# A change to a kernel

A Trainium2 kernel in Tile for eight cores. Each change is traced through the code before it is run; then its result is given, and at the end why.

## The inputs

From the reference program:

~~~python
D_MODEL = 1024
BATCH = 1
SEQ = 512
DEPTH = 2
GRID_W = 64
CTX_LEN = 256
ROPE_DIM = 64
ROPE_BASE = 10000.0
EPS = 1e-6
HG_HEADS = 4
HG_DIM = 128
HG_W = HG_HEADS * HG_DIM
MLA_HEADS = 4
MLA_NOPE = 128
MLA_ROPE = ROPE_DIM
MLA_V = 128
MLA_Q_RANK = 384
MLA_KV_RANK = 256
DA_HEADS = 4
DA_DIM = ROPE_DIM
DA_V = 2 * DA_DIM
RT_HEADS = 4
RT_K = ROPE_DIM
RT_V = 128
MLP_HIDDEN = 4 * D_MODEL
CHUNK = 64
Q_BLOCK = 128
ADA_STD = 0.5
N_EVEN = (DEPTH + 1) // 2
N_ODD = DEPTH // 2
A_SPLITS = (HG_W, HG_W, HG_W, HG_W, HG_W, MLA_Q_RANK, MLA_KV_RANK, MLA_ROPE)
C_SPLITS = (DA_HEADS * 2 * DA_DIM, DA_HEADS * 2 * DA_DIM, DA_HEADS * DA_V,
            RT_HEADS * RT_K, RT_HEADS * RT_K, RT_HEADS * RT_V, RT_HEADS * RT_V)
A_IN = sum(A_SPLITS)
C_IN = sum(C_SPLITS)
MIX_W = HG_W + MLA_HEADS * MLA_V
kernel_name = "hybrid_hgrn2_mla_diffattn_retnet_dit"
~~~

The reference program's inputs, by name, type and shape, before any split over the cores:

~~~text
x: bfloat16 [1, 512, 1024]
c: bfloat16 [1, 1024]
ctx: bfloat16 [1, 256, 1024]
c_ctx: bfloat16 [1024]
ada_w: bfloat16 [2, 1024, 6144]
ada_b: bfloat16 [2, 6144]
norm_w: bfloat16 [2, 2, 1024]
w_o: bfloat16 [2, 1024, 1024]
mlp_w1: bfloat16 [2, 1024, 4096]
mlp_w2: bfloat16 [2, 4096, 1024]
a_w_in: bfloat16 [1, 1024, 3264]
hg_lb: bfloat16 [1, 2, 512]
hg_norm: bfloat16 [1, 128]
mla_q_norm: bfloat16 [1, 384]
mla_kv_norm: bfloat16 [1, 256]
mla_w_uq: bfloat16 [1, 384, 768]
mla_w_ukv: bfloat16 [1, 256, 1024]
mla_qk_q: bfloat16 [1, 192]
mla_qk_k: bfloat16 [1, 192]
c_w_in: bfloat16 [1, 1024, 3072]
da_lambda: bfloat16 [1, 4, 64]
da_qk_q: bfloat16 [1, 64]
da_qk_k: bfloat16 [1, 64]
da_subln: bfloat16 [1, 128]
rt_decay: bfloat16 [1, 2, 4]
rt_norm: bfloat16 [1, 128]
~~~

## The kernel

This version passes the check below. Parts that the changes do not touch are left out, as marked.

~~~python
import math
import numpy as np
import ml_dtypes
import concourse.bass as bass
from concourse import mybir
BF = mybir.dt.bfloat16
F32 = mybir.dt.float32
F16 = mybir.dt.float16
ACT = mybir.ActivationFunctionType
ALU = mybir.AluOpType
AX = mybir.AxisListType
ALL = ("core_a", "core_b", "hbm")
GROUPS = [list(range(8))]
# ... lines 14 to 22 left out
def _tables():
    t = np.arange(128)
    lv = [64, 32, 16, 8, 4, 2, 1]
    M = np.zeros((128, 8, 128), np.float32)
    K = np.zeros((128, 8, 128), np.float32)
    for i, H in enumerate(lv):
# ... lines 29 to 40 left out
    TKr = TK.copy()
# ... lines 42 to 53 left out
    rope = np.zeros((128, 2, 6, 64), np.float32)
    for s, c in enumerate(NAT):
        if c < 2:
            rope[:, 0, s] = 1.0
        else:
            rope[:, 0, s] = cos[(c - 2) * 128:(c - 1) * 128]
            rope[:, 1, s] = sin[(c - 2) * 128:(c - 1) * 128]
    dist = np.zeros((2, 128, 6, 2, 128), np.float32)
    for d in range(2):
        for s, c in enumerate(NAT):
# ... lines 64 to 67 left out
    return mall, k2, rope.reshape(128, 768), dist.reshape(2, 128, 1536).astype(np.float16)
def kernel(tc, ins, outs):
    nc = tc.nc
    V, S, PE, G, SP = nc.vector, nc.scalar, nc.tensor, nc.gpsimd, nc.sync
# ... lines 72 to 84 left out
    h_v, d_v = ps_v // 2, ps_v % 2
    from contextlib import ExitStack
    with ExitStack() as es:
# ... lines 88 to 92 left out
        def T(shape, dt, name, tag=None):
            return sb.tile(shape, dt, name=name, tag=tag or name)
        def M(shape, dt, name, tag=None):
            return cur[0].tile(shape, dt, name=name, tag=tag or name)
        def X(shape, dt, tag, bufs=None):
            return cur[1].tile(shape, dt, name=tag, tag=tag, **({"bufs": bufs} if bufs else {}))
        def W(shape, dt, tag, bufs=None):
            return wk.tile(shape, dt, name=tag, tag=tag, **({"bufs": bufs} if bufs else {}))
        def PA(dt=F32):
            return psa.tile([128, 512 if dt == F32 else 1024], dt, name="pa", tag="pa")
        def PB(dt=F32):
            return psb.tile([128, 1024 if dt == F32 else 2048], dt, name="pb", tag="pb")
# ... lines 105 to 116 left out
        def load_ada(l, s, eng):
            pp = ps_sp if eng is SP else ps_act
            eng.dma_start(out=ada[l][s], in_=ins["ada_w"][l].rearrange("(k p) n -> p k n", p=128)[:, :, bass.ds(pp * 128 + s * 1024, 128)])
        xr = [T([128, 2, 1024], BF, f"xr{p}", f"R4{p}") for p in range(3)]
        xin = ins["x"][0].rearrange("(a b p) f -> b p a f", b=2, p=128)
        S.dma_start(out=rows[0:8, :], in_=ins["c"][0].rearrange("(k p) -> k p", p=128))
        S.dma_start(out=rows[8:16, :], in_=ins["c_ctx"][:].rearrange("(k p) -> k p", p=128))
        S.dma_start(out=idb[:], in_=t_idb[:])
        S.dma_start(out=rows[16:20, :], in_=ins["norm_w"][:].rearrange("a b f -> (a b) f"))
        load_ada(0, 1, SP)
        load_ada(0, 0, SP)
        SP.dma_start(out=rows[20:32, :], in_=ins["ada_b"][:].rearrange("l (s f) -> (l s) f", f=1024)[:, bass.ds(ps_sp * 128, 128)])
        SP.dma_start(out=xr[0][:], in_=ins["ctx"][0].rearrange("(c p) f -> p c f", p=128))
        SP.dma_start(out=xr[1][:], in_=xin[0])
        SP.dma_start(out=xr[2][:], in_=xin[1])
        awin = ins["a_w_in"][0].rearrange("(k p) n -> p k n", p=128)
        w_lat = T([128, 8, 128], BF, "w_lat", "wb")
        w_hg = T([128, 8, 512], BF, "w_hg", "wa")
        SP.dma_start(out=idf[:], in_=t_idf[:])
        def in_weights(src):
            for dst, off in ((w_lat[:], lat_off), (w_hg[:, :, 0:128], 512 + d_sp * 512 + h_sp * 128),
                             (w_hg[:, :, 128:256], 1536 + h_sp * 128), (w_hg[:, :, 256:384], h_sp * 128), (w_hg[:, :, 384:512], 2048 + h_sp * 128)):
                V.tensor_copy(dst[:, 0, 0:1], src)
                SP.dma_start(out=dst, in_=awin[:, :, bass.ds(off, 128)])
# ... lines 141 to 148 left out
        gn = M([128, 2, 192], BF, "gn")
        rope = T([128, 2, 6, 64], F32, "rope")
        def second_loads():
# ... lines 152 to 156 left out
            SP.dma_start(out=mM[:], in_=t_m[bass.ds(d_sp, 1)].rearrange("a p f -> p (a f)"))
            SP.dma_start(out=mK[:].rearrange("p a b -> p (a b)"), in_=t_k[bass.ds(d_sp, 1)].rearrange("a p f -> p (a f)"))
            SP.dma_start(out=wukv[:], in_=ins["mla_w_ukv"][0].rearrange("(k p) n -> p k n", p=128)[:, :, bass.ds(h_sp * 256, 256)])
            SP.dma_start(out=wuq[:], in_=ins["mla_w_uq"][0].rearrange("(k p) n -> p k n", p=128)[:, :, bass.ds(h_sp * 192, 192)])
            SP.dma_start(out=gn[:, 0, :], in_=ins["mla_qk_q"][0].partition_broadcast(128))
            SP.dma_start(out=gn[:, 1, :], in_=ins["mla_qk_k"][0].partition_broadcast(128))
            SP.dma_start(out=rope[:].rearrange("p a b c -> p (a b c)"), in_=t_rope[:])
# ... lines 164 to 181 left out
        def late_loads():
            load_layer(0, T)
            SP.dma_start(out=distt_s[:], in_=t_dist[bass.ds(d_sp, 1)].rearrange("a p f -> p (a f)"))
            SP.dma_start(out=lamr[:].rearrange("p a b -> p (a b)"), in_=ins["da_lambda"][0].rearrange("a b -> (a b)").partition_broadcast(128))
            SP.dma_start(out=decr[:], in_=ins["rt_decay"][0][:, bass.ds(h_sp, 1)].rearrange("a b -> (a b)").partition_broadcast(128))
            cwin = ins["c_w_in"][0].rearrange("(k p) n -> p k n", p=128)
            SP.dma_start(out=w_ckv[:, :, 0:128], in_=cwin[:, :, bass.ds(512 + h_sp * 128, 128)])
            SP.dma_start(out=w_ckv[:, :, 128:192], in_=cwin[:, :, bass.ds(1792 + h_sp * 64, 64)])
            SP.dma_start(out=w_ckv[:, :, 192:320], in_=cwin[:, :, bass.ds(1024 + h_sp * 128, 128)])
            SP.dma_start(out=w_ckv[:, :, 320:448], in_=cwin[:, :, bass.ds(2048 + h_sp * 128, 128)])
            SP.dma_start(out=w_cq[:, :, 0:128], in_=cwin[:, :, bass.ds(h_sp * 128, 128)])
            SP.dma_start(out=w_cq[:, :, 128:192], in_=cwin[:, :, bass.ds(1536 + h_sp * 64, 64)])
            SP.dma_start(out=w_cg[:], in_=cwin[:, :, bass.ds(2560 + h_sp * 128, 128)])
# ... lines 195 to 201 left out
        def rstd(o, i, n):
            S.activation(o, i, ACT.Ln, bias=epsc[:], scale=1.0 / n)
            S.activation(o, o, ACT.Exp, scale=-0.5)
        def times_sigmoid(o, x, n):
            e = W([128, n], F32, "silu_e")
            S.activation(e[:], x, ACT.Exp, scale=-1.0)
            S.activation(e[:], e[:], ACT.Ln, bias=1.0)
            S.activation(e[:], e[:], ACT.Exp, scale=-1.0)
            V.tensor_tensor(o, x, e[:], ALU.mult)
        def silu(o, src, n):
            t = W([128, n], F32, "silu_t")
            V.tensor_scalar(t[:], src, -80.0, None, ALU.max)
            times_sigmoid(o, t[:], n)
        group = {}
        def open_group(bufs, n):
# ... lines 217 to 231 stand in the diff
            bcast_all(dst, src, f"R p {ax} -> S p R {ax}")
        def a2a(dst, src):
            n = len(src.shape) - 2
            ax = " ".join("abcd"[:n])
            bcast_all(dst, src, f"R p S {ax} -> S p R {ax}", rearr=True)
        pr = PA(BF)
        PE.transpose(pr[:, 0:64], rows[:], idb[0:64, 0:64])
        cols = T([128, 64], F32, "cols")
        V.tensor_copy(cols[:], pr[:, 0:64])
# ... lines 241 to 247 left out
        def mod_raw(l, ss):
            pm = PA()
            for s in ss:
                for k in range(8):
                    PE.matmul(pm[:, 2 * s:2 * s + 2], lhsT=ada[l][s][:, k, :], rhs=scT[:].rearrange("p (v k) -> p k v", v=2)[:, k, :], start=k == 0, stop=k == 7)
            a, b = ss[0], ss[-1] + 1
            V.tensor_tensor(mod[l][:, a:b, :], pm[:, 2 * a:2 * b].rearrange("p (s v) -> p s v", v=2),
                            cols[:, 20 + 6 * l + a:20 + 6 * l + b].unsqueeze(2).to_broadcast([128, b - a, 2]), ALU.add)
        def mod_derive(l, ss):
            if 5 in ss:
                V.tensor_scalar(g2x[l][:], mod[l][:, 5, :], 16.0, None, ALU.mult)
            for i in range(2):
                if 3 * i + 1 in ss:
                    V.tensor_scalar(amul[l][:, i, :], mod[l][:, 3 * i + 1, :], 1.0, cols[:, 16 + 2 * l + i:17 + 2 * l + i], ALU.add, ALU.mult)
        def modulation(l, ss):
            mod_raw(l, ss)
            mod_derive(l, ss)
        def stream_ada1(s):
            t = T([128, 8, 128], BF, f"ada1_{s}", f"adas{s % 2}")
            ada[1][s] = t[:]
            load_ada(1, s, SP)
            mod_raw(1, [s])
            mod_derive(1, [s])
        g2x = [T([128, 2], F32, f"g2x{l}") for l in range(2)]
        modg = T([128, 8, 4], F32, "modg")
        open_group([modg[:]], 1)
        modulation(0, [0, 1])
# ... lines 275 to 282 stand in the diff
            gens, active = list(gens), []
            while gens or active:
                while gens and len(active) < width:
                    active.append(gens.pop(0))
                for g in list(active):
                    try:
                        next(g)
                    except StopIteration:
                        active.remove(g)
        xo = [T([128, 256], F32, f"xo{p}") for p in range(3)]
        xT = [T([128, 8, 256], BF, f"xT{p}", f"R3{p}") for p in range(3)]
        XH = [T([128, 8, 256], F16, f"XH{p}", f"R1{p}") for p in range(3)]
        rs0 = M([128, 6], F32, "rs0")
        Rb = M([128, 768], F32, "Rb")
        for p in range(3):
# ... lines 298 to 300 left out
            for hf in range(2):
                px = PA(BF)
# ... lines 303 to 305 left out
                V.tensor_copy(xT[p][:, 4 * hf:4 * hf + 4, :].rearrange("p a b -> p (a b)"), px[:])
            V.tensor_copy(xo[p][:], xT[p][:, bass.ds(ps_v, 1), :].rearrange("p a b -> p (a b)"))
        rstd(rs0[:], rs0[:], 1024)
        for p in range(3):
            pR = PA()
            for c in range(2):
                PE.matmul(pR[:, c * 128:c * 128 + 128], lhsT=rs0[:, 2 * p + c:2 * p + c + 1].to_broadcast([128, 128]), rhs=idf[:], start=True, stop=True)
            S.copy(Rb[:, p * 256:p * 256 + 256], pR[:, 0:256])
        whl = [W([128, 2, 8, 128], F16, "w2s") for v in range(2)]
        def lat_weights(v):
            for k in range(8):
                S.activation(whl[v][:, 0, k, :], w_lat[:, k, :], ACT.Copy, scale=modg[:, k, v:v + 1])
                V.scalar_tensor_tensor(whl[v][:, 1, k, :], w_lat[:, k, :], modg[:, k, v:v + 1], whl[v][:, 0, k, :], ALU.mult, ALU.subtract)
# ... lines 319 to 344 stand in the diff
        V.tensor_scalar(sub_s[:], cols2[:, 7:8], 1.0 - lam_init, None, ALU.mult)
        latg = M([128, 1], F32, "latg")
        V.tensor_copy(latg[:], cols2[:, bass.ds(lat_gi, 1)])
        blg = M([128, 2], F32, "blg")
        V.tensor_scalar(blg[:], bcol[:, 0, :], latg[:], None, ALU.mult)
        def silu_b(o, src, R, i, v, n):
            t = W([128, n], F32, "silu_t")
            V.tensor_tensor(t[:], src, R, ALU.mult)
            V.tensor_scalar(t[:], t[:], bcol[:, i, v:v + 1], -80.0, ALU.add, ALU.max)
            yield
            times_sigmoid(o, t[:], n)
        def stat_send(p, xoa, sgt):
            sq = W([128, 256], BF, "nsq", 2)
            S.activation(sq[:], xoa, ACT.Square)
            pq = PA()
            for c in range(2):
                PE.matmul(pq[:, c:c + 1], lhsT=sq[:, c * 128:c * 128 + 128], rhs=ones_c[:], start=True, stop=True)
# ... lines 362 to 369 stand in the diff
            pR = PA()
            for c in range(2):
                PE.matmul(pR[:, c * 128:c * 128 + 128], lhsT=tot[:, c:c + 1].to_broadcast([128, 128]), rhs=idf[:], start=True, stop=True)
            xn = W([128, 256], F32, "nxn", 3)
            V.tensor_tensor(xn[:], pR[:, 0:256], xoa, ALU.mult)
            return xn
        def norm_out(xn, l, i, p, hdst):
# ... lines 377 to 384 stand in the diff
            for b in range(2):
                for a in range(2):
                    o = a * 32 + b * 16
# ... lines 388 to 399 stand in the diff
        orx = [M([128, 8, 128], F16, f"orx{p}") for p in range(3)]
        open_group([t[:] for t in LH + LL + LSQ + orx], 12)
        qT = M([128, 768], F16, "hqT")
        kT = M([128, 768], F16, "hkT")
        kN = M([128, 6, 128], F16, "hkN")
        gN = M([128, 6, 128], F16, "hgN")
        vN = M([128, 6, 128], F16, "hvN")
        gT = M([128, 3, 256], F16, "hgT")
        def lat_lane(p):
            v = 1 if p == 0 else 0
            pl = PA()
            for i in range(2):
                for k in range(8):
                    PE.matmul(pl[:, 0:256], lhsT=whl[v][:, i, k, :], rhs=xT[p][:, k, :], start=i + k == 0, stop=i * k == 7)
            t = X([128, 256], F32, "kk2")
            V.tensor_tensor(t[:], pl[:, 0:256], Rb[:, p * 256:p * 256 + 256], ALU.mult)
            yield
            sq = W([128, 256], BF, "nsq", 2)
            S.activation(sq[:], t[:], ACT.Square, bias=bcol[:, 0, v:v + 1])
# ... lines 419 to 434 stand in the diff
            for c in range(2):
                pz = PA()
                for k in range(8):
                    PE.matmul(pz[:, 0:256], lhsT=XH[p][:, k, c * 128:c * 128 + 128], rhs=w_hg[:, k, 0:256], start=k == 0, stop=k == 7)
                r = rs0[:, 2 * p + c:2 * p + c + 1]
                V.scalar_tensor_tensor(zt[:, c, :], pz[:, 0:128], r, bzv[:, v, 0:128], ALU.mult, ALU.add)
                V.scalar_tensor_tensor(vN[:, 2 * p + c, :], pz[:, 128:256], r, bzv[:, v, 128:256], ALU.mult, ALU.add)
            yield
# ... lines 443 to 446 left out
            S.activation(az[:], az[:], ACT.Exp, scale=-1.0)
# ... lines 448 to 450 left out
            yield
# ... lines 452 to 454 left out
            yield
            pk = PA(F16)
            for c in range(2):
                PE.transpose(pk[:, c * 128:c * 128 + 128], kN[:, 2 * p + c, :], idh[:])
            S.copy(kT[:, p * 256:p * 256 + 256], pk[:, 0:256])
        def hgq_lane(p):
            v = 1 if p == 0 else 0
            pq = PA()
            for k in range(8):
                PE.matmul(pq[:, 0:256], lhsT=w_hg[:, k, 256:384], rhs=XH[p][:, k, :], start=k == 0, stop=k == 7)
            yield from silu_b(qT[:, p * 256:p * 256 + 256], pq[:, 0:256], Rb[:, p * 256:p * 256 + 256], 1, v, 256)
        def gate_lane(p):
            v = 1 if p == 0 else 0
            pg = PA()
            for k in range(8):
                PE.matmul(pg[:, 0:256], lhsT=w_hg[:, k, 384:512], rhs=XH[p][:, k, :], start=k == 0, stop=k == 7)
            yield from silu_b(gT[:, p, :], pg[:, 0:256], Rb[:, p * 256:p * 256 + 256], 2, v, 256)
# ... lines 472 to 475 left out
        def hgc_lane(p):
            s0, sl = 2 * p, slice(2 * p, 2 * p + 2)
            ex = W([128, 2, 8, 128], F16, "w2s")
            for c in range(2):
                pe = PB()
                for b in range(2):
                    PE.matmul(pe[:, b * 512:b * 512 + 512], lhsT=gN[:, s0 + c, :], rhs=mM[:, b * 512:b * 512 + 512], start=True, stop=True)
                S.activation(ex[:, c].rearrange("p a b -> p (a b)"), pe[:], ACT.Exp)
            pt = PA()
            for c in range(2):
                PE.matmul(pt[:, c * 128:c * 128 + 128], lhsT=mM[:, 1024:1152], rhs=gN[:, s0 + c, :], start=True, stop=True)
                PE.matmul(pt[:, 256 + c:257 + c], lhsT=gN[:, s0 + c, :], rhs=mM[:, 1152:1153], start=True, stop=True)
            et = X([128, 2, 128], F16, "et", 2)
            S.activation(et[:].rearrange("p a b -> p (a b)"), pt[:, 0:256], ACT.Exp)
            S.activation(DEC[:, sl], pt[:, 256:258], ACT.Exp)
            yield
            q2 = qT[:, s0 * 128:s0 * 128 + 256].rearrange("p (c t) -> p c t", c=2)
            k2_ = kT[:, s0 * 128:s0 * 128 + 256].rearrange("p (c t) -> p c t", c=2)
            qd = X([128, 2, 7, 128], F16, "qd", 2)
            kh = X([128, 2, 128], F16, "kh", 2)
            for c in range(2):
                V.tensor_tensor(qd[:, c], ex[:, c, 0:7, :], q2[:, c].unsqueeze(1).to_broadcast([128, 7, 128]), ALU.mult)
                V.tensor_tensor(ex[:, c, 0:7, :], ex[:, c, 0:7, :], k2_[:, c].unsqueeze(1).to_broadcast([128, 7, 128]), ALU.mult)
            V.tensor_tensor(kh[:], et[:], kN[:, sl, :], ALU.mult)
            V.tensor_tensor(QH[:, sl, :], ex[:, :, 7, :], q2, ALU.mult)
            yield
            AMp[p] = T([128, 2, 8, 128], F16, f"AM{p}", f"R3{p}")
            for c in range(2):
                pc = PB()
                for l in range(8):
                    lt, rt = (ex[:, c, l, :], qd[:, c, l, :]) if l < 7 else (k2_[:, c], q2[:, c])
                    PE.matmul(pc[:, l * 128:l * 128 + 128], lhsT=lt, rhs=rt, start=True, stop=True)
                V.tensor_tensor(AMp[p][:, c].rearrange("p a b -> p (a b)"), pc[:], mK[:].rearrange("p a b -> p (a b)"), ALU.mult)
            pv = PA()
            for c in range(2):
                PE.matmul(pv[:, c * 128:c * 128 + 128], lhsT=kh[:, c, :], rhs=vN[:, s0 + c, :], start=True, stop=True)
            S.copy(KV[:, sl, :].rearrange("p a b -> p (a b)"), pv[:, 0:256])
        SIN = M([128, 6, 128], F16, "SIN")
        state = [None]
        def hg_states(i0, i1):
# ... lines 516 to 520 left out
            for i in range(i0, i1):
                st = state[0]
                a, b = A_[i], B_[i]
                idx = d_v * (b - a) + a if b >= a else a - d_v * (a - b)
                V.tensor_copy(SIN[:, bass.ds(idx, 1), :].rearrange("p a b -> p (a b)"), st[:])
                if i < 5:
                    state[0] = X([128, 128], F32, "st")
                    V.scalar_tensor_tensor(state[0][:], st[:], DEC[:, bass.ds(idx, 1)], KV[:, bass.ds(idx, 1), :].rearrange("p a b -> p (a b)"), ALU.mult, ALU.add)
        YG = [None] * 3
        Y = [T([128, 2, 128], F16, f"Y{p}") for p in range(3)]
        def hg_send(p):
            po = PA()
            for c in range(2):
                s = 2 * p + c
                o = po[:, c * 128:c * 128 + 128]
                for l in range(8):
                    PE.matmul(o, lhsT=vN[:, s, :], rhs=AMp[p][:, c, l, :], start=l == 0, stop=False)
                PE.matmul(o, lhsT=SIN[:, s, :], rhs=QH[:, s, :], start=False, stop=True)
            ox = W([128, 4, 2, 128], F16, "hid")
            po_ = po[:, 0:256].rearrange("p (a b) -> p a b", a=2)
            V.tensor_copy(ox[:, 0], po_)
# ... lines 542 to 549 stand in the diff
            sq = X([128, 128], BF, "osq")
            S.activation(sq[:], of[:], ACT.Square)
            yield
            pn = PA()
            PE.matmul(pn[:, 0:128], lhsT=ones_m[:], rhs=sq[:], start=True, stop=True)
            R = X([128, 128], F32, "oR")
            rstd(R[:], pn[:, 0:128], 128)
            yield
            V.scalar_tensor_tensor(of[:], of[:], cols2[:, 6:7], R[:], ALU.mult, ALU.mult)
            V.tensor_tensor(Y[p][:, 0, :], of[:], gT[:, p, bass.ds(d_v * 128, 128)], ALU.mult)
        def rope_apply(dst, x, tc_, ts_, n, w, tag):
            t2 = X([128, n, w], F32, tag + "2")
            V.tensor_tensor(dst, x, tc_, ALU.mult)
            xs = x.rearrange("p n (a b c) -> p n a b c", b=2, c=16)
            t2s = t2[:].rearrange("p n (a b c) -> p n a b c", b=2, c=16)
            tss = ts_.rearrange("p n (a b c) -> p n a b c", b=2, c=16)
            for b in range(2):
                V.tensor_tensor(t2s[:, :, :, b, :], xs[:, :, :, 1 - b, :], tss[:, :, :, b, :], ALU.mult)
            V.tensor_tensor(dst, dst, t2[:], ALU.add)
        LT = M([128, 6, 2], F32, "LT")
        LTo = M([128, 3], F32, "LTo")
        mkT = M([128, 2, 768], F16, "mkT")
        mkR = M([128, 768], F16, "mkR")
        mkL = M([64, 768], F16, "mkL")
# ... lines 574 to 579 stand in the diff
            V.tensor_scalar(LT[:, sl, 0], LT[:, sl, 0], 256.0 / 384.0, None, ALU.mult)
            rstd(LT[:, sl, :], LT[:, sl, :], 256)
            pk = PB()
            for c in range(2):
                lc = slice(c * 128, c * 128 + 128)
                o = pk[:, c * 512:c * 512 + 512]
                for i, L in enumerate((LH[p], LL[p])):
                    for k in range(2):
                        PE.matmul(o[:, 0:256], lhsT=L[:, 3 + k, lc], rhs=wukv[:, k, :], start=i + k == 0, stop=i + k == 2)
                for i, L in enumerate((LH[p], LL[p])):
                    PE.matmul(o[:, 256:320], lhsT=L[64:128, 5, lc], rhs=idh[64:128, 64:128], start=i == 0, stop=i == 1)
            kv = X([128, 2, 320], F32, "kvs")
            S.copy(kv[:], pk[:].rearrange("p (c n) -> p c n", c=2)[:, :, 0:320])
            sk = LT[:, sl, 1]
            yield
# ... lines 595 to 602 left out
            rope_apply(rr[:], kv[:, :, 256:320], mk_c[:, sl, :], mk_s[:, sl, :], 2, 64, "kr")
            yield
# ... lines 605 to 607 left out
            for c in range(2):
                S.activation(mV[:, 2 * p + c, :], kv[:, c, 128:256], ACT.Copy, scale=sk[:, c:c + 1])
            yield
            V.tensor_tensor(s2[:, :, 1], s2[:, :, 0], sk, ALU.mult)
            kf = X([128, 2, 192], F32, "kkf")
            for c in range(2):
                V.scalar_tensor_tensor(kf[:, c, 0:128], kv[:, c, 0:128], s2[:, c, 1:2], gn[:, 1, 0:128], ALU.mult, ALU.mult)
            V.tensor_tensor(kf[:, :, 128:192], rr[:], s2[:, :, 0].unsqueeze(2).to_broadcast([128, 2, 64]), ALU.mult)
            kk = X([128, 2, 2, 192], F16, "kk")
            S.copy(kk[:, :, 0, :], kf[:])
            k2_ = X([128, 2, 128], F16, "kk2")
            S.copy(k2_[:].rearrange("p n (a b) -> p n a b", a=2), kf[:, :, 128:192].unsqueeze(2).to_broadcast([128, 2, 2, 64]))
            yield
            V.tensor_tensor(kk[:, :, 1, :], kf[:], kk[:, :, 0, :], ALU.subtract)
            pt = PA(F16)
# ... lines 623 to 628 left out
            S.copy(mkT[:, :, cs], pt[:, 0:512].rearrange("p (a b) -> p a b", a=2))
            S.copy(mkR[:, cs], pt[:, 512:768])
            S.copy(mkL[:, cs], pt[0:64, 768:1024])
        def mq_lane():
            V.tensor_copy(LTo[:].unsqueeze(2), LT[:, :, 0].rearrange("p (a b) -> p a b", b=2)[:, :, bass.ds(d_v, 1)])
            qs = X([128, 3, 192], F32, "kvs")
            for p in range(3):
                LO = X([128, 2, 3, 128], F16, "LO", 1)
                for i, L in enumerate((LH[p], LL[p])):
                    S.copy(LO[:, i], L[:, 0:3, bass.ds(d_a * 128, 128)])
                pq = PA()
                for i in range(2):
                    for k in range(3):
                        PE.matmul(pq[:, 0:192], lhsT=LO[:, i, k, :], rhs=wuq[:, k, :], start=i + k == 0, stop=i + k == 3)
                V.tensor_copy(qs[:, p, :], pq[:, 0:192])
                yield
            s2 = X([128, 2, 3], F32, "qs2")
            for p in range(3):
                j_ = X([128, 192], F32, "ksq", 1)
                S.activation(j_[:], qs[:, p, :], ACT.Square, accum_out=s2[:, 0, p:p + 1])
            rr = X([128, 3, 64], F32, "krq", 1)
            rope_apply(rr[:], qs[:, :, 128:192], mq_c[:], mq_s[:], 3, 64, "kr")
            yield
            V.tensor_tensor(s2[:, 0], s2[:, 0], LTo[:], ALU.mult)
            V.tensor_tensor(s2[:, 0], s2[:, 0], LTo[:], ALU.mult)
            rstd(s2[:, 0], s2[:, 0], 192)
            yield
            V.tensor_tensor(s2[:, 1], s2[:, 0], LTo[:], ALU.mult)
            kf = X([128, 3, 192], F32, "kkf")
            for p in range(3):
                V.scalar_tensor_tensor(kf[:, p, 0:128], qs[:, p, 0:128], s2[:, 1, p:p + 1], gn[:, 0, 0:128], ALU.mult, ALU.mult)
            V.tensor_tensor(kf[:, :, 128:192], rr[:], s2[:, 1].unsqueeze(2).to_broadcast([128, 3, 64]), ALU.mult)
            kk = X([128, 3, 3, 128], F16, "kk")
            S.copy(kk[:, :, 0, :], kf[:, :, 0:128])
            S.copy(kk[:, :, 2, 0:64], kf[:, :, 128:192])
            yield
            V.tensor_tensor(kk[:, :, 1, :], kf[:, :, 0:128], kk[:, :, 0, :], ALU.subtract)
            V.tensor_tensor(kk[:, :, 2, 64:128], kf[:, :, 128:192], kk[:, :, 2, 0:64], ALU.subtract)
            pt = PB(F16)
            for p in range(3):
                for i in range(3):
                    PE.transpose(pt[:, (p * 3 + i) * 128:(p * 3 + i) * 128 + 128], kk[:, p, i, :], idh[:])
            S.copy(mqA[:].rearrange("p a b c -> p (a b c)"), pt[:, 0:1152])
        smbufs = [2]
        def softmax(ps, n, scale):
            m = X([128, 1], F32, "smm", 4)
            V.tensor_reduce(m[:], ps[:, 0:n], AX.X, ALU.max)
            V.tensor_scalar(m[:], m[:], -scale, None, ALU.mult)
            P = X([128, 768], F16, "qd", smbufs[0])
            r = X([128, 1], F32, "smr", 4)
            S.activation(P[:, 0:n], ps[:, 0:n], ACT.Exp, bias=m[:], scale=scale, accum_out=r[:])
            V.reciprocal(r[:], r[:])
            return P, r
        def pv(po, P, ns, vt):
            pt = PA(F16)
# ... lines 684 to 690 left out
        def att_lane(p):
            n = 256 if p == 0 else 768
            ps = PB()
            for a in range(0, n, 512):
                b = min(n, a + 512)
                terms = [(mqA[:, p, 0, :], mkT[:, 0, a:b]), (mqA[:, p, 0, :], mkT[:, 1, a:b]), (mqA[:, p, 1, :], mkT[:, 0, a:b]),
                         (mqA[:, p, 2, :], mkR[:, a:b]), (mqA[0:64, p, 2, :], mkL[:, a:b])]
                for i, (lt, rt) in enumerate(terms):
                    PE.matmul(ps[:, a:b], lhsT=lt, rhs=rt, start=i == 0, stop=i == 4)
            P, r = softmax(ps, n, msc)
            yield
            S.activation(P[:, 0:n], P[:, 0:n], ACT.Copy, scale=r[:])
            yield
# ... lines 704 to 716 stand in the diff
        YG = [T([128, 8, 2, 128], F16, f"YG{p}", f"R1{p}") for p in range(3)]
        Hm = [T([128, 8, 256], F16, f"Hm{p}", f"R2{p}") for p in range(3)]
        RV = [T([128, 8, 256], F16, f"RV{p}", f"R3{p}") for p in range(3)]
        H1 = [T([128, 8, 256], F16, f"H1{p}", f"R4{p}") for p in range(3)]
        nsg = [T([128, 8, 2], F32, f"nsg{i}") for i in range(6)]
        open_group([t[:] for t in YG + Hm + RV + H1 + nsg], 18)
# ... lines 723 to 734 stand in the diff
                PE.matmul(po[:, 0:256], lhsT=wo[l][:, k, :], rhs=yv[:, k % 4, :, k // 4, :], start=k == 0, stop=k == 7)
            V.scalar_tensor_tensor(xo[p][:], po[:, 0:256], mod[l][:, 2, v:v + 1], xo[p][:], ALU.mult, ALU.add)
# ... lines 737 to 742 stand in the diff
                for mm in range(2):
                    mt = 2 * m + mm
                    for k in range(8):
                        PE.matmul(ph[:, mm * 256:mm * 256 + 256], lhsT=w1[l][:, k, mt * 128:mt * 128 + 128], rhs=H2[:, k, :], start=k == 0, stop=k == 7)
                rl = W([128, 512], F16, "rl")
                S.activation(rl[:], ph[:], ACT.Relu, scale=0.25)
                V.tensor_tensor(hid[:, 2 * m:2 * m + 2, :].rearrange("p a b -> p (a b)"), rl[:], rl[:], ALU.mult)
            if l == 0:
                load_next(p, hid)
            src = W([128, 8, 256], F16, "w2s")
            for f in range(4):
                pf = PA()
                for ff in range(2):
                    ft = 2 * f + ff
                    for k in range(4):
                        PE.matmul(pf[:, ff * 256:ff * 256 + 256], lhsT=w2[l][:, k, ft * 128:ft * 128 + 128], rhs=hid[:, k, :], start=k == 0, stop=k == 3)
                dst = src[:, 2 * f:2 * f + 2, :].rearrange("p a b -> p (a b)")
                if f % 2:
# ... lines 761 to 768 stand in the diff
            V.scalar_tensor_tensor(xo[p][:], pr_[:, 0:256], g2x[l][:, v:v + 1], xo[p][:], ALU.mult, ALU.add)
        def layer0_tail(p):
            yield from proj_mlp(0, p, YG[p], Hm[p], RV[p], nsg[p])
            xn = yield from stat_send(p, xo[p][:], nsg[3 + p])
            norm_out(xn, 1, 0, p, H1[p])
        mx = ExitStack()
        smbufs[0] = 4
        cur[0] = mx.enter_context(tc.sbuf_pool(name="m1", bufs=1))
        cur[1] = mx.enter_context(tc.sbuf_pool(name="x1", bufs=2))
        wos[1], w1s[1], w2s_[1] = M([128, 8, 128], BF, "wo1"), M([128, 8, 512], BF, "w1_1"), M([128, 4, 1024], BF, "w2_1")
        def load_next(p, src):
            t, name = ((wos, "w_o"), (w1s, "mlp_w1"), (w2s_, "mlp_w2"))[p]
            V.tensor_copy(t[1][:, 0, 0:1], src[:, 0, 0:1])
            SP.dma_start(out=t[1][:], in_=ins[name][1].rearrange("(k p) n -> p k n", p=128))
        def interleave(gens, order):
            for i in order:
                next(gens[i], None)
        tails = [layer0_tail(p) for p in range(3)]
        interleave(tails, [0, 1, 0, 2, 1, 0, 2, 1, 0, 2])
        interleave(tails, [0, 1, 1, 2, 2])
        close_group()
# ... lines 790 to 804 stand in the diff
        V.tensor_reduce(lamv[:], lp[:], AX.X, ALU.add)
        S.activation(lamv[:], lamv[:], ACT.Exp)
        nlam = M([128, 1], F32, "nlam")
        V.tensor_tensor(nlam[:], lamv[:, 1:2], lamv[:, 0:1], ALU.subtract)
        V.tensor_scalar(nlam[:], nlam[:], lam_init, None, ALU.subtract)
        lg = M([128, 2], F32, "lg")
        l1 = M([128, 2], F32, "l1")
        S.activation(l1[:], decr[:], ACT.Abs)
        S.activation(l1[:], l1[:], ACT.Exp, scale=-1.0)
# ... lines 814 to 821 left out
        for s in range(6):
            e1 = W([128, 256], F32, "silu_e")
            e2 = W([128, 256], F32, "silu_t")
            if s < 2:
                S.activation(e1[:], dv_[:, s, :], ACT.Exp, scale=lg[:, 0:1])
                S.activation(e2[:], dv_[:, s, :], ACT.Exp, scale=nlg[:], bias=c768[:])
            else:
                for e, sg, op, col in ((e1, 1.0, ALU.is_ge, 0), (e2, -1.0, ALU.is_le, 1)):
                    t0 = W([128, 256], F32, "nxn", 3)
                    V.tensor_scalar(t0[:], dv_[:, s, :], sg, 0.0, ALU.mult, ALU.max)
                    S.activation(t0[:], t0[:], ACT.Exp, scale=lg[:, col:col + 1])
# ... lines 833 to 841 left out
        def qk_side(x, n, tc_, ts_, dstT, dstR, tag):
# ... lines 843 to 849 left out
            rope_apply(t[:], x, tc_, ts_, n, 192, tag + "r")
            kk = X([128, n, 192], F16, tag + "kk")
            V.tensor_tensor(kk[:].rearrange("p n (a b) -> p n a b", a=3), t[:].rearrange("p n (a b) -> p n a b", a=3),
                            rs[:].unsqueeze(3).to_broadcast([128, n, 3, 64]), ALU.mult)
            pt = PA(F16)
            for c in range(n):
                PE.transpose(pt[:, c * 128:c * 128 + 128], kk[:, c, 0:128], idh[:])
                PE.transpose(pt[0:64, 256 + c * 128:384 + c * 128], kk[:, c, 128:192], idh[:])
# ... lines 858 to 863 stand in the diff
                    PE.matmul(pk[:, c * 512:c * 512 + 448], lhsT=H1[p][:, k, c * 128:c * 128 + 128], rhs=w_ckv[:, k, :], start=k == 0, stop=k == 7)
            kv = pk[:].rearrange("p (c n) -> p c n", c=2)
            S.copy(cV[:, 2 * p:2 * p + 2, :], kv[:, :, 192:448])
            qk_side(kv[:, :, 0:192], 2, ck_c[:, 2 * p:2 * p + 2, :], ck_s[:, 2 * p:2 * p + 2, :],
                    dkT[:, p * 256:p * 256 + 256], rkT[:, p * 256:p * 256 + 256], "ck")
            if p:
                V.tensor_copy(Ho[:, :, p - 1, :], H1[p][:, :, bass.ds(d_v * 128, 128)])
                pq = PA()
                for k in range(8):
                    PE.matmul(pq[:, 0:192], lhsT=Ho[:, k, p - 1, :], rhs=w_cq[:, k, :], start=k == 0, stop=k == 7)
                qk_side(pq[:, 0:192].unsqueeze(1), 1, cq_c[:, p - 1:p, :], cq_s[:, p - 1:p, :], dqT[:, p - 1, :], rqT[:, p - 1, :], "cq")
        pg = PA()
# ... lines 876 to 878 left out
        Y1 = [M([128, 2, 128], F16, f"Y1{q}") for q in range(2)]
        YH = [T([128, 8, 2, 128], F16, f"YH{q}", f"R1{q}") for q in range(2)]
        Hm1 = [T([128, 8, 256], F16, f"Hn{q}", f"R2{q}") for q in range(2)]
        RV1 = [T([128, 8, 256], F16, f"RW{q}", f"R3{q}") for q in range(2)]
        fg = [T([128, 8, 2, 128], BF, f"fg{q}", f"R4{q}") for q in range(2)]
        nsg1 = [T([128, 8, 2], F32, f"nsh{i}") for i in range(2)]
        open_group([t[:] for t in YH + Hm1 + RV1 + fg + nsg1], 10)
        AR = M([128, 6, 256], F16, "AR")
        for s2 in range(3):
            pr_ = PA()
# ... lines 889 to 892 left out
        pro = PA()
        for s in range(6):
            PE.matmul(pro[:, 0:256], lhsT=cV[:, s, 128:256], rhs=AR[:, s, :], start=s == 0, stop=s == 5)
        def head_norm(dst, src, n, gcol, gate, tag):
            sq = X([128, n], BF, tag + "q")
            S.activation(sq[:], src, ACT.Square)
            pn = PA()
# ... lines 900 to 902 left out
            if gate is not None:
                V.tensor_tensor(R[:], R[:], gate, ALU.mult)
            V.scalar_tensor_tensor(dst, src, gcol, R[:], ALU.mult, ALU.mult)
        yr = M([128, 256], F16, "yr")
        head_norm(yr[:], pro[:, 0:256], 256, cols2[:, 8:9], rg[:].rearrange("p a b -> p (a b)"), "rn")
        for q in range(2):
            Ps = []
            for c in range(2):
                ps = PB()
                for a, b in ((0, 512), (512, 768)):
                    PE.matmul(ps[:, a:b], lhsT=dqT[64 * c:64 * c + 64, q, :], rhs=dkT[64 * c:64 * c + 64, a:b], start=True, stop=True)
                Ps.append(softmax(ps, 768, 0.125))
            (P0, r0), (P1, r1) = Ps
            V.tensor_tensor(r1[:], r1[:], nlam[:], ALU.mult)
            V.tensor_scalar(P0[:], P0[:], r0[:], None, ALU.mult)
            V.scalar_tensor_tensor(P0[:], P1[:], r1[:], P0[:], ALU.mult, ALU.add)
            po = PA()
# ... lines 920 to 926 stand in the diff
            xb = W([128, 256], F16, "xb")
            V.tensor_copy(xb[:], xo[p][:])
            pt = PA(F16)
            for c in range(2):
# ... lines 931 to 937 stand in the diff
        interleave([layer1_tail(q) for q in range(2)], [0, 1, 0, 1, 0, 1, 0, 1])
        close_group()
        mx.close()
~~~

## The check

Each version is built for the chip and then run in the instruction-level simulator with its race detector on. The run must end, and the outputs must be finite and agree with the reference within bounds. A version can fail by a data race, a semaphore race, a deadlock, NaN or inf, wrong values, a read of memory that it has not written, or a refusal by the build. The simulator fills memory that was never written with NaN and refuses most reads of bytes that still belong to an earlier tile. Tile gives a tile its slot at its first write; tiles of one tag take their slots in the order in which the code first writes them, while other ready work may be reordered; a deadlock over slots is found when the kernel is built. The race detector takes semaphore waits and drains, with what follows from them, as order. Queue order serves between TensorE's matmuls and transposes, except in the row-tile case below; on another engine it does not order a compute instruction's write after an earlier compute instruction's read, whatever the distance. It also counts as data races, when nothing orders them, two engines on one PSUM bank and 32-partition quadrant, reads included; two matmuls from different row tiles of one tiling mode into one bank and quadrant; and two Pool instructions in which different Q7 cores both read or both write the same 16 partitions, the cores being counted from each operand's start partition. A wait on an engine's compute instruction covers its earlier compute instructions. Most reads of SBUF or PSUM bytes last written under another tensor's name are refused, padding included.

## Change 1, to the kernel above

~~~diff
--- before.py
+++ after.py
@@ -217,15 +217,26 @@
             group["cm"] = tc.collective(replica_groups=GROUPS, shared_outs=bufs, sems=n)
             group["cc"] = group["cm"].__enter__()
             group["i"] = 0
+            group["open"] = []
+        def arrive(dst):
+            for e in list(group["open"]):
+                if e[0] is dst:
+                    e[1].wait_inc(e[2], e[3], acquire=[dst[:]], expected_ns=e[4])
+                    group["open"].remove(e)
         def close_group():
+            for e in list(group["open"]):
+                arrive(e[0])
             group["cm"].__exit__(None, None, None)
-        def bcast_all(dst, src, pat, rearr=False):
-            cc = group["cc"]
+        def bcast_all(tile, src, pat, rearr=False):
+            cc, dst = group["cc"], tile[:]
             r = cc.sems[group["i"]]
             group["i"] += 1
             kw = {"rearrange": pat} if rearr else {"repeat": pat}
             inc = cc.remote_dma_broadcast_einops(dst, src, remote_sem=r, **kw)
-            cc.wait_inc(r, inc, acquire=[dst])
+            n = 1
+            for d in dst.shape:
+                n *= d
+            group["open"].append((tile, cc, r, inc, 1500 + n * 2 // 330))
         def ag(dst, src):
             n = len(src.shape) - 1
             ax = " ".join("abcd"[:n])
@@ -275,8 +286,9 @@
         mods = T([128, 4], F32, "mods")
         V.tensor_copy(mods[:, 0:2], amul[0][:, 0, :])
         V.tensor_copy(mods[:, 2:4], mod[0][:, 0, :])
-        ag(modg[:], mods[:])
+        ag(modg, mods[:])
         close_group()
+        sh16 = T([128, 8, 2], F16, "sh16")
         in_weights(mods[:, 0:1])
         second_loads()
         def lanes(gens, width):
@@ -319,26 +331,27 @@
         def scale_x(p):
             v = 1 if p == 0 else 0
             for k in range(8):
-                V.tensor_scalar(XH[p][:, k, :], xT[p][:, k, :], modg[:, k, v:v + 1], None, ALU.mult)
+                if k % 4 == 3:
+                    S.activation(XH[p][:, k, :], xT[p][:, k, :], ACT.Copy, scale=modg[:, k, v:v + 1])
+                else:
+                    V.tensor_scalar(XH[p][:, k, :], xT[p][:, k, :], modg[:, k, v:v + 1], None, ALU.mult)
+        V.tensor_copy(sh16[:], modg[:, :, 2:4])
         lat_weights(1)
-        scale_x(0)
         lat_weights(0)
-        scale_x(1)
-        scale_x(2)
-        sh16 = T([128, 8, 2], F16, "sh16")
-        V.tensor_copy(sh16[:], modg[:, :, 2:4])
         bzv = M([128, 2, 256], F32, "bzv")
-        for v in range(2):
-            pb = PA()
-            for k in range(8):
-                PE.matmul(pb[:, 0:256], lhsT=sh16[:, k, v:v + 1].to_broadcast([128, 128]), rhs=w_hg[:, k, 0:256], start=k == 0, stop=k == 7)
-            V.tensor_copy(bzv[:, v, :], pb[:, 0:256])
+        def shift_zv():
+            for v in range(2):
+                pb = PA()
+                for k in range(8):
+                    PE.matmul(pb[:, 0:256], lhsT=sh16[:, k, v:v + 1].to_broadcast([128, 128]), rhs=w_hg[:, k, 0:256], start=k == 0, stop=k == 7)
+                S.copy(bzv[:, v, :], pb[:, 0:256])
         bcol = M([128, 3, 2], F32, "bcol")
-        for i, ws in enumerate((w_lat[:], w_hg[:, :, 256:384], w_hg[:, :, 384:512])):
+        def shift_col(i, ws):
             pb = PA()
             for k in range(8):
                 PE.matmul(pb[:, 0:2], lhsT=ws[:, k, :], rhs=sh16[:, k, :], start=k == 0, stop=k == 7)
             V.tensor_copy(bcol[:, i, :], pb[:, 0:2])
+        shift_col(0, w_lat[:])
         pr2 = PA(BF)
         PE.transpose(pr2[:, 0:32], rows2[:], idb[0:32, 0:32])
         V.tensor_copy(cols2[:], pr2[:, 0:32])
@@ -362,8 +375,9 @@
             ss = W([128, 2], F32, "nss", 3)
             V.tensor_copy(ss[:], pq[:, 0:2])
             sg = sgt
-            ag(sg[:], ss[:])
-            yield
+            ag(sg, ss[:])
+            yield
+            arrive(sg)
             tot = W([128, 2], F32, "ntot", 3)
             V.tensor_reduce(tot[:], sg[:].rearrange("p r c -> p c r"), AX.X, ALU.add)
             rstd(tot[:], tot[:], 1024)
@@ -377,8 +391,7 @@
             v = 1 if p == 0 else 0
             hm = W([128, 256], F16, "nhm", 2)
             V.tensor_scalar(hm[:], xn[:], amul[l][:, i, v:v + 1], mod[l][:, 3 * i, v:v + 1], ALU.mult, ALU.add)
-            ag(hdst[:], hm[:])
-        modulation(0, [2, 3, 4, 5])
+            ag(hdst, hm[:])
         def rope_tab(dst_c, dst_s, cc, ssn, g, ns):
             V.tensor_tensor(dst_c, cc, g.unsqueeze(1).to_broadcast([128, ns, 64]), ALU.mult)
             gs = g.rearrange("p (a b c) -> p a b c", a=2, b=2)
@@ -388,12 +401,13 @@
                     V.tensor_tensor(dst_s[:, :, o:o + 16], ssn[:, :, o:o + 16],
                                     gs[:, a, 1 - b, :].unsqueeze(1).to_broadcast([128, ns, 16]), ALU.mult)
         ropo = T([128, 2, 3, 64], F32, "ropo")
-        for p in range(3):
-            V.tensor_copy(ropo[:, :, p, :], rope[:, :, bass.ds(d_v + 2 * p, 1), :].rearrange("p a b c -> p a (b c)"))
         mk_c = M([128, 6, 64], F32, "mk_c"); mk_s = M([128, 6, 64], F32, "mk_s")
         mq_c = M([128, 3, 64], F32, "mq_c"); mq_s = M([128, 3, 64], F32, "mq_s")
-        rope_tab(mk_c[:], mk_s[:], rope[:, 0], rope[:, 1], gn[:, 1, 128:192], 6)
-        rope_tab(mq_c[:], mq_s[:], ropo[:, 0], ropo[:, 1], gn[:, 0, 128:192], 3)
+        def rope_tables():
+            for p in range(3):
+                V.tensor_copy(ropo[:, :, p, :], rope[:, :, bass.ds(d_v + 2 * p, 1), :].rearrange("p a b c -> p a (b c)"))
+            rope_tab(mk_c[:], mk_s[:], rope[:, 0], rope[:, 1], gn[:, 1, 128:192], 6)
+            rope_tab(mq_c[:], mq_s[:], ropo[:, 0], ropo[:, 1], gn[:, 0, 128:192], 3)
         LH = [T([128, 8, 256], F16, f"LH{p}", f"R4{p}") for p in range(3)]
         LL = [T([128, 8, 256], F16, f"LL{p}", f"R2{p}") for p in range(3)]
         LSQ = [M([128, 8, 2], F32, f"LSQ{p}") for p in range(3)]
@@ -419,16 +433,16 @@
             lm = X([128, 2, 256], F16, "kk")
             S.activation(lm[:, 0, :], t[:], ACT.Identity, scale=latg[:], bias=blg[:, v:v + 1])
             V.tensor_scalar(t[:], t[:], latg[:], blg[:, v:v + 1], ALU.mult, ALU.add)
-            ag(LH[p][:], lm[:, 0, :])
+            ag(LH[p], lm[:, 0, :])
             yield
             V.tensor_tensor(lm[:, 1, :], t[:], lm[:, 0, :], ALU.subtract)
-            ag(LL[p][:], lm[:, 1, :])
+            ag(LL[p], lm[:, 1, :])
             pq = PA()
             for c in range(2):
                 PE.matmul(pq[:, c:c + 1], lhsT=sq[:, c * 128:c * 128 + 128], rhs=ones_c[:], start=True, stop=True)
             lsqm = X([128, 2], F32, "lsqm")
             V.tensor_copy(lsqm[:], pq[:, 0:2])
-            ag(LSQ[p][:], lsqm[:])
+            ag(LSQ[p], lsqm[:])
         def hgp_lane(p):
             v = 1 if p == 0 else 0
             zt = X([128, 2, 128], F32, "kvs")
@@ -542,8 +556,9 @@
             for q in (1, 2):
                 S.copy(ox[:, q], po_)
             V.tensor_copy(ox[:, 3], ox[:, 0])
-            a2a(orx[p][:], ox[:].rearrange("p a b c -> p (a b) c"))
+            a2a(orx[p], ox[:].rearrange("p a b c -> p (a b) c"))
         def hg_out(p):
+            arrive(orx[p])
             of = X([128, 128], F32, "of")
             V.tensor_tensor(of[:], orx[p][:, bass.ds(h_v * 2, 1), :].rearrange("p a b -> p (a b)"),
                             orx[p][:, bass.ds(h_v * 2 + 1, 1), :].rearrange("p a b -> p (a b)"), ALU.add)
@@ -574,6 +589,8 @@
         mV = M([128, 6, 128], F16, "mV")
         mqA = M([128, 3, 3, 128], F16, "mqA")
         def mk_lane(p):
+            for t_ in (LSQ[p], LH[p], LL[p]):
+                arrive(t_)
             sl = slice(2 * p, 2 * p + 2)
             V.tensor_reduce(LT[:, sl, 0], LSQ[p][:, 0:3, :].rearrange("p r c -> p c r"), AX.X, ALU.add)
             V.tensor_reduce(LT[:, sl, 1], LSQ[p][:, 3:5, :].rearrange("p r c -> p c r"), AX.X, ALU.add)
@@ -704,13 +721,22 @@
             po = PA()
             pv(po[:, 0:128], P, n // 128, mV)
             S.copy(Y[p][:, 1, :], po[:, 0:128])
-        lanes([f(p) for p in range(3) for f in (lat_lane, hgp_lane, hgq_lane)], 4)
-        lanes([gate_lane(0), hgc_lane(0), gate_lane(1), hgc_lane(1), gate_lane(2), hgc_lane(2)], 3)
+        lanes([lat_lane(p) for p in range(3)], 2)
+        scale_x(0)
+        shift_zv()
+        scale_x(1)
+        shift_col(1, w_hg[:, :, 256:384])
+        scale_x(2)
+        shift_col(2, w_hg[:, :, 384:512])
+        lanes([f(p) for p in range(3) for f in (hgp_lane, hgq_lane, gate_lane)], 3)
+        rope_tables()
+        lanes([hgc_lane(0), mk_lane(0), hgc_lane(1), mk_lane(1), hgc_lane(2), mk_lane(2)], 3)
+        modulation(0, [2, 3, 4, 5])
         hg_states(0, 6)
         for p in range(3):
             hg_send(p)
+        lanes([mq_lane()], 1)
         close_group()
-        lanes([mk_lane(0), mk_lane(1), mk_lane(2), mq_lane()], 4)
         for s_ in range(6):
             stream_ada1(s_)
         late_loads()
@@ -723,12 +749,13 @@
         def y_lane(p):
             yield from att_lane(p)
             yield from hg_out(p)
-            ag(YG[p][:], Y[p][:])
+            ag(YG[p], Y[p][:])
         lanes([y_lane(p) for p in range(3)], 3)
         mx.close()
         def proj_mlp(l, p, yg, H2, rv, sgt):
             wo, w1, w2 = wos, w1s, w2s_
             v = 1 if p == 0 else 0
+            arrive(yg)
             po = PA()
             yv = yg[:].rearrange("p (h f) w t -> p h f w t", f=2)
             for k in range(8):
@@ -737,6 +764,7 @@
             xn = yield from stat_send(p, xo[p][:], sgt)
             norm_out(xn, l, 1, p, H2)
             yield
+            arrive(H2)
             hid = W([128, 4, 256], F16, "hid")
             for m in range(2):
                 ph = PA()
@@ -761,8 +789,9 @@
                     S.copy(dst, pf[:])
                 else:
                     V.tensor_copy(dst, pf[:])
-            a2a(rv[:], src[:])
-            yield
+            a2a(rv, src[:])
+            yield
+            arrive(rv)
             pr_ = PA()
             for r in range(8):
                 PE.matmul(pr_[:, 0:256], lhsT=idh[:], rhs=rv[:, r, :], start=r == 0, stop=r == 7)
@@ -790,15 +819,15 @@
         ck_c = M([128, 6, 192], F32, "ck_c"); ck_s = M([128, 6, 192], F32, "ck_s")
         cq_c = M([128, 2, 192], F32, "cq_c"); cq_s = M([128, 2, 192], F32, "cq_s")
         rope_tab(ck_c[:, :, 0:64], ck_s[:, :, 0:64], rope[:, 0], rope[:, 1], gr[:, 1, :], 6)
-        G.tensor_copy(ck_c[:, :, 64:128], ck_c[:, :, 0:64])
-        G.tensor_copy(ck_s[:, :, 64:128], ck_s[:, :, 0:64])
+        V.tensor_copy(ck_c[:, :, 64:128], ck_c[:, :, 0:64])
+        V.tensor_copy(ck_s[:, :, 64:128], ck_s[:, :, 0:64])
         V.tensor_scalar(ck_c[:, :, 128:192], rope[:, 0], 0.125, None, ALU.mult)
         V.tensor_scalar(ck_s[:, :, 128:192], rope[:, 1], 0.125, None, ALU.mult)
         rope_tab(cq_c[:, :, 0:64], cq_s[:, :, 0:64], ropo[:, 0, 1:3], ropo[:, 1, 1:3], gr[:, 0, :], 2)
-        G.tensor_copy(cq_c[:, :, 64:128], cq_c[:, :, 0:64])
-        G.tensor_copy(cq_s[:, :, 64:128], cq_s[:, :, 0:64])
-        G.tensor_copy(cq_c[:, :, 128:192], ropo[:, 0, 1:3])
-        G.tensor_copy(cq_s[:, :, 128:192], ropo[:, 1, 1:3])
+        V.tensor_copy(cq_c[:, :, 64:128], cq_c[:, :, 0:64])
+        V.tensor_copy(cq_s[:, :, 64:128], cq_s[:, :, 0:64])
+        V.tensor_copy(cq_c[:, :, 128:192], ropo[:, 0, 1:3])
+        V.tensor_copy(cq_s[:, :, 128:192], ropo[:, 1, 1:3])
         lp = M([128, 2, 64], F32, "lp")
         lamv = M([128, 2], F32, "lamv")
         V.tensor_tensor(lp[:], lamr[:].rearrange("p (a b) c -> p a b c", b=2)[:, :, 0, :], lamr[:].rearrange("p (a b) c -> p a b c", b=2)[:, :, 1, :], ALU.mult)
@@ -858,6 +887,7 @@
             S.copy(dstT, pt[:, 0:n * 128])
             V.tensor_copy(dstR, pt[0:64, 256:256 + n * 128])
         for p in range(3):
+            arrive(H1[p])
             pk = PB()
             for c in range(2):
                 for k in range(8):
@@ -920,7 +950,7 @@
             pv(po[:, 0:128], P0, 6, cV[:, :, 0:128])
             head_norm(Y1[q][:, 0, :], po[:, 0:128], 128, sub_s[:], None, "dn")
             V.tensor_copy(Y1[q][:, 1, :], yr[:, q * 128:q * 128 + 128])
-            ag(YH[q][:], Y1[q][:])
+            ag(YH[q], Y1[q][:])
         def layer1_tail(q):
             p = q + 1
             yield from proj_mlp(1, p, YH[q], Hm1[q], RV1[q], nsg1[q])
@@ -931,7 +961,7 @@
                 PE.transpose(pt[:, c * 128:c * 128 + 128], xb[:, c * 128:c * 128 + 128], idh[:])
             xt = W([128, 2, 128], BF, "xt")
             V.tensor_copy(xt[:].rearrange("p a b -> p (a b)"), pt[:, 0:256])
-            ag(fg[q][:], xt[:])
+            ag(fg[q], xt[:])
             for c in range(2):
                 r0 = (2 * c + q) * 128
                 (SP if c else S).dma_start(out=out[0, r0:r0 + 128, :].rearrange("t (r f) -> t r f", r=8), in_=fg[q][:, :, c, :])
~~~

### Trace

1. The hunks in order.
 - `open_group`, `close_group`, `bcast_all`: the wait leaves `bcast_all`. Each send is appended to `group["open"]`, and `arrive(tile)` or `close_group` issues `wait_inc`.
 - modg: `ag(modg, ...)`; `sh16` is allocated earlier.
 - `scale_x`: each k with k % 4 == 3 moves to ScalarE. `shift_zv` and `shift_col` become functions.
 - `stat_send`: `arrive(sg)` after the yield.
 - `norm_out`: passes the tile; `modulation(0, [2..5])` leaves this spot.
 - `rope_tables` is deferred.
 - `lat_lane`: three sends of tiles LH, LL, LSQ.
 - `hg_send` sends orx; `hg_out` and `mk_lane` gain arrives.
 - The lane order is rewritten; `mq_lane` runs alone before `close_group`.
 - `y_lane` and `proj_mlp`: arrives for yg, H2, rv.
 - Pool copies of the layer 1 tables move to VectorE.
 - The layer 1 loop gains `arrive(H1[p])`.
 - YH and fg sends pass tiles.

2. The bookkeeping. `arrive` tests `e[0] is dst`, iterates over a copy and removes the entry. `close_group` copies the list again, so every remaining send is waited on before `__exit__`. The tuple holds the sem, the increment and a time estimate; for fg, n = 128·8·2·128 = 262144, giving 1500 + 1588 = 3088. The semaphore index advances once per send as before, so each send keeps its own semaphore. Each receiver must therefore be checked for an arrive between the send and the first read.

3. Group 1, modg. `ag(modg, mods[:])` is followed at once by `close_group()`. The reads in `sh16`, `lat_weights` and `scale_x` come after it. The line `close_group()` settles this one.

4. Group 2, LH, LL, LSQ, orx: 3·3 + 3 = 12 sends, matching `open_group(..., 12)`. Readers of LH, LL and LSQ are `mk_lane` and `mq_lane`. `mk_lane(p)` opens with `for t_ in (LSQ[p], LH[p], LL[p]): arrive(t_)`, and the lat lanes have run to their ends by then. `mq_lane` reads all three p, and it is traced after every mk lane. orx is read in `hg_out` after the group is closed; its arrive finds an empty list and does nothing, harmlessly, since `close_group` already waited.

5. Does the new lane order read anything before it is written? `lat_lane` reads `whl`, `Rb`, `bcol[:, 0]`, `latg`, `blg`; `shift_col(0, w_lat[:])` precedes `blg`. `hgp_lane` reads XH and `bzv`; `scale_x` and `shift_zv` come before. `silu_b` reads `bcol` 1 and 2, written by `shift_col(1, ...)` and `shift_col(2, ...)` before the lanes start. `mk_lane` reads `mk_c`, written by `rope_tables()` just before. `mq_lane` reads `mq_c` from the same call. `modulation(0, [2, 3, 4, 5])` precedes the first use of `mod[0][:, 2]` in `proj_mlp`. Program order gives Tile the producer in each case.

6. Slots in the lanes. hgc, mk at width 3: round 1 has hgc0, mk0, hgc1. The hgc lanes finish in three steps, then mk1 and hgc2 join mk0, so at most two mk lanes hold `kvs` or `kkf` at once, and x-pool depth there is printed only in part. The hgp, hgq, gate lanes have at most two holders of `silu_t` by the same count, since hgq and gate end in their second step. No cycle shows.

7. Operand legality. `S.activation(XH..., ACT.Copy, scale=modg[:, k, v:v+1])` takes a [128,1] pointer scale, bf16 in and f16 out, in SBUF. `S.copy(bzv[:, v, :], pb[:, 0:256])` reads PSUM, which ScalarE may do. The moved VectorE copies have a single input each and SBUF on both sides. All legal.

8. Group 3. `proj_mlp` has `arrive(yg)` before its matmuls, `stat_send` has `arrive(sg)` before the reduce, `arrive(H2)` stands before the hidden matmuls and `arrive(rv)` before the identity sums. H1 is read after `close_group()`. Steps per tail: 4 from `proj_mlp` plus one more yield, 5 in all; the two orders give each tail 4+1, 3+2 and 3+2 trips. Every receiver has its wait.

9. Group 4: YH, two nsh, Hm1, RV1, fg, 10 sends. The first four kinds pass through `proj_mlp` as above. What of fg? The printed tail is `ag(fg[q], xt[:])`, then directly `for c in range(2):` with `(SP if c else S).dma_start(out=out[...], in_=fg[q][:, :, c, :])`. No `arrive(fg[q])` stands between them; the hunk is contiguous. Formerly `cc.wait_inc(r, inc, acquire=[dst])` inside `bcast_all` separated the two. Now the only wait for fg is in the `close_group()` that follows `interleave(...)`, after both output DMAs are traced.

10. What does that DMA then see? The arriving bytes come from eight cores, and only the remote semaphore tells of their landing. The Trainium skill's DMA page says that the completion semaphore is the ordering an author has, and that a DMA reading what an earlier one writes must wait on it. SP and ACT wait on nothing that shows the peers' data is in. `fg[q]` sits in tag `R4{q}`, whose bytes were last written as `H1{q}`. Even if Tile ties the read to this core's own send, seven of the eight rows along dim 1 come from others. So the read can meet bytes still under H1's name. The same pair is also an unordered write and read, which a race detector would report if the bytes had arrived.

11. Could later code rescue it? `close_group` waits after the DMA is traced; a later acquire only has to follow the read. Nothing rescues it.

12. Weighing. One fault is found, present for both q: the output DMAs read `fg[q]` with no wait on its arrival. With SP mostly idle in layer 1, the read can be issued well before the peers' writes land, so it should meet another tile's bytes at the read itself, before the race with the later remote write is seen. A data race is the close second label. Forecast: a read of bytes not yet written under fg's name.

Verdict before the run: it reads memory that it has not written, or goes out of bounds (chance of passing: 4 in 100).

### Result

The version failed with a data race.

~~~text
concourse.bass_interp.WorkerRaceCondition: Worker process crashed during simulation: 3 (exit code 1), 5 (exit code 1), 6 (exit code 1)
Worker 3 raised bass_rust.RaceCondition: Multi-core race on fg0_2420: prior op issued by core 2, current op issued by core 2 (detected on core 2)
READ(fg0_2420) without proper synchronization with prior op WRITE(fg0_2420) that updates collective_9_88 to 36, but this READ only waited on collective_9_88 >= 32. The current op is SDMA packets on HWDGE queue of SP (qSPDynamicHW) engines 0,1,2,3,4,5,6,7,8,9,10,11,12,13,14,15 (#52 on engine 0).
Prior Instruction I-2804 :  PL RemoteDMABroadcastHostgenTriggerAnt wait:S[DVE_88]>=457 out=[dt.bfloat16@fg0_2420_set:[[2048, 128], [1, 2048]]] in=[dt.bfloat16@xt_2802_set:[[256, 128], [1, 256]]] contiguous_bytes=512 remote_sem=110 remote_sem_name=collective_9_88 local_sem_update=SyncUpdate(sync_type='semaphore', id=133, ant_name='DMAHOSTGEN3_88', update_mode='sem-add-imm', update_value=16, update_reg=None) src_stride_d=0 src_stride_i=262144 src_stride_j=0 dst_stride_s=512 dst_stride_i=262144 dst_stride_j=0 dim_i=128 dim_j=1 dst_shared=False cce=0 cce_dtype=0 replica_group_size=8 port_peer_only [cut]
Current Instruction I-2806 :  SP DMACopy wait:S[DMAHW1_88]>=112 out=[dt.bfloat16@out_set+262144:[[128, 1024], [1, 1], [1, 128]]] in=[dt.bfloat16@fg0_2420_set+128:[[2048, 128], [256, 8], [1, 128]]] queue=qSPDynamicHW mode=Copy oob_is_err=True cce_op=AluOpType.bypass single_packet=False ant_dge_precooked=False  update:S[DMAHW1_88]+=16 layer=timed_kernel
Prior Instruction Traceback:
File "kernel.py", line 968, in kernel
interleave([layer1_tail(q) for q in range(2)], [0, 1, 0, 1, 0, 1, 0, 1])
File "kernel.py", line 814, in interleave
next(gens[i], None)
File "kernel.py", line 964, in layer1_tail
ag(fg[q], xt[:])
File "kernel.py", line 243, in ag
bcast_all(dst, src, f"R p {ax} -> S p R {ax}")
File
~~~

## Why change 1 failed

Another version passed the same check. Against the failing version:

~~~diff
--- before.py
+++ after.py
@@ -962,9 +962,11 @@
             xt = W([128, 2, 128], BF, "xt")
             V.tensor_copy(xt[:].rearrange("p a b -> p (a b)"), pt[:, 0:256])
             ag(fg[q], xt[:])
+            yield
+            arrive(fg[q])
             for c in range(2):
                 r0 = (2 * c + q) * 128
                 (SP if c else S).dma_start(out=out[0, r0:r0 + 128, :].rearrange("t (r f) -> t r f", r=8), in_=fg[q][:, :, c, :])
-        interleave([layer1_tail(q) for q in range(2)], [0, 1, 0, 1, 0, 1, 0, 1])
+        interleave([layer1_tail(q) for q in range(2)], [0, 1] * 5)
         close_group()
         mx.close()
~~~

In `layer1_tail` the line `ag(fg[q], xt[:])` still sends, but only queues its wait in `group["open"]`. The loop after it traces `dma_start(... in_=fg[q][:, :, c, :])` at once, and the only `wait_inc` for fg comes in the final `close_group()`. The settled rule is that `cc.wait_inc`, as called here, merely declares a coming count, and of this core's reads and writes of the `acquire=` buffers only the later ones wait for it. Both output DMAs precede it, so neither waits.

The message fits: I-2806, the SP half (c = 1, q = 0, hence `out_set+262144`), reads `fg0_2420` knowing only `collective_9_88` >= 32, while core 2's own I-2804 write raises it to 36. A repeat push gives 16 in all, 2 per sender, so the full count would be 48; 36 is the second of eight increments.

The repair's `yield` and `arrive(fg[q])` put the declaration before the DMAs, which is a cure. `[0, 1] * 5` pays for the extra step: each tail now needs five trips instead of four.

On a chip this does harm: no printed wait holds the output DMA until eight cores' slices land, and the Trainium skill's DMA page says nothing orders DMAs across engines, so stale bytes can reach `out`.

The trace in hindsight. Steps 9 to 11 found the real fault and the missing wait. Steps 10 and 12 then chose the wrong label. Step 10 said a race detector "would report if the bytes had arrived", and step 12 that the read meets another tile's bytes "before the race with the later remote write is seen". Step 12 assumed an order of detection without checking it. The certain fault in the printed code was the absent ordering; a read of H1's bytes depends on timing. The report even names this core's own write as the unwaited one. How idle SP is does not by itself decide the label.

Step 8 counts rightly: the three yields of `proj_mlp` (one in `stat_send`, one after `norm_out`, one after `a2a`) make four steps, and the second `stat_send` adds one, so four yields and five trips. Its total and its split of the orders are right. The step named no second fault.

To carry over. When a wait moves out of a send helper into a separate call, check every reader of each sent buffer, the output DMAs included, for that call before it. A reader with none is an unordered access, so forecast a race if the bytes have arrived by then, and a read of an earlier tile's bytes if they have not.
